# A change to a kernel

A Trainium2 kernel in raw Bass. Each change is traced through the code before it is run; then its result is given, and at the end why.

## The inputs

From the reference program:

~~~python
D_MODEL = 1024
BATCH = 1
SEQ = 512
DEPTH = 1
CHUNK = 64
MIX_WIDTH = D_MODEL
LRU_WIDTH = MIX_WIDTH // 2
ATT_WIDTH = MIX_WIDTH - LRU_WIDTH
LRU_BLOCKS = 8
LRU_BLOCK_W = LRU_WIDTH // LRU_BLOCKS
CONV_W = 4
LRU_C = 8.0
ATT_HEADS = 8
ATT_HEAD_DIM = ATT_WIDTH // ATT_HEADS
Q_BLOCK = 128
D_FF = -(-8 * D_MODEL // (3 * 256)) * 256
IN_COLS = 2 * LRU_WIDTH + 3 * ATT_WIDTH
EPS = 1e-6
GRID_W = 64
HEAD_DIM = 64
NA_HEADS = 8
NA_KH_MAX = 8
NA_KW = 16
NA_QBLK = 16
NA_BAND = 2 * NA_KW
NA_W = NA_HEADS * HEAD_DIM
GQA_HEADS = 8
GQA_KV_HEADS = 2
GQA_QBLK = 128
ROPE_THETA = 10000.0
GQA_Q_W = GQA_HEADS * HEAD_DIM
GQA_KV_W = GQA_KV_HEADS * HEAD_DIM
MEM_TOKENS = 256
MEM_HEADS = 4
MEM_HEAD_DIM = 128
MEM_W = MEM_HEADS * MEM_HEAD_DIM
N_BRANCH = 3
BRANCH_WIDTH = 512
GATE_W = N_BRANCH * D_MODEL
IN_W = 3 * NA_W + GQA_Q_W + 2 * GQA_KV_W + MEM_W + GATE_W
N_EXPERTS = 16
EC_CAPACITY_FACTOR = 2
D_FF_EXPERT = 1024
LN_EPS = 1e-5
RMS_EPS = 1e-6
NEG_INF = -1e30
def setup_inputs(seed=0):
    out = dict(first_inputs(seed))
    for name, value in second_inputs(seed + 1).items():
        if name != "x":
            out[name + "_2"] = value
    return out
def setup_inputs(seed=0):
    import zlib
    import numpy as np
    out = dict(_drawn_inputs(seed))
    spreads = {}
    factors = {'b_rg': 8.0,
     'b_ig': 8.0,
     'b_gate_2': 8.0,
     'na_rpb_2': 28.167,
     'gqa_q_gain_2': 8.0,
     'gqa_k_gain_2': 8.0,
     'ln2_b_2': 2.751}
    for name, (base, spread) in spreads.items():
        noise = np.random.default_rng([zlib.crc32(name.encode()), seed]).standard_normal(out[name].shape)
        drawn = base * np.exp(spread * noise) if base else spread * noise
        out[name] = __import__('jax').numpy.asarray(drawn.astype(out[name].dtype))
    for name, factor in factors.items():
        out[name] = (out[name] * factor).astype(out[name].dtype)
    return out
~~~

## The kernel

This version passes the check below. Parts that the changes do not touch are left out, as marked.

~~~python
from contextlib import ExitStack
import numpy as np
import concourse.bass as bass
from concourse import mybir
P = 128
S = 512
D = 1024
KT = D // P
TT = S // P
UC = 256
DFF = 2816
E = 16
CAP = 64
DFE = 1024
M = 256
QE = 4
# ... lines 17 to 21 left out
ALPHA = 2.0 ** 0.25
# ... lines 23 to 33 left out
V_GMIX, V_GFFN, V_CW, V_CB, V_BRG, V_BIG, V_LAM, V_GLRU, V_GATT, V_BG, V_GQ = 0, 8, 16, 32, 36, 40, 44, 48, 52, 56, 80
V_N = 80 + 128
V_GFIN = V_N
class Step:
    def __init__(self, kind, counts, after=None, kw=None, dst=None, src=None,
                 u=None, w=None, c0=0, K=KT, mode=None, evac=None, nt=S, row0=0, who=(), r0=0,
                 dh=None, dl=None, nf=0, T=TT, k0=0, cols=UC, scale=None, perm=False, f32=False, const=1.0, n0=0,
                 d=0, grow=None, rows=None,
                 att=None, h=0, half=0, n=0, hs=(), qt=(), nkt=(), a=None):
        self.kind, self.counts, self.after, self.kw, self.dst, self.src = kind, counts, after, kw, dst, src
        self.u, self.w, self.c0, self.K, self.mode, self.evac = u, w, c0, K, mode, evac
        self.nt, self.row0, self.who, self.r0 = nt, row0, who, r0
        self.dh, self.dl, self.nf, self.T, self.scale = dh, dl, nf, T, scale
        self.perm, self.f32, self.const, self.n0 = perm, f32, const, n0
        self.d, self.grow, self.rows = d, grow, rows
        self.k0, self.cols = k0, cols
        self.att, self.h, self.half, self.n, self.qt, self.nkt, self.a = att, h, half, n, qt, nkt, a
        self.hs = hs
        self.c = self.o = None
def number(plan):
    at = {}
    for st in plan:
        st.at = dict(at)
        for s, n in st.counts.items():
            at[s] = at.get(s, 0) + n
        st.end = dict(at)
    return at
def build(nc, x, w_in, w_out, w_ffn_in, w_ffn_out, mem, w_in2, w_memkv, w_branch, w_out2, w_router,
          w_gu, w_down, w_rg, w_ig, rows, rpb, vecs, consts, out):
    ctx = ExitStack()
    base = (nc.sbuf_base + 63) // 64 * 64
    def at(name, kb, shape, dt=F32):
        return nc.alloc_sbuf_tensor_at(name, shape, dt, offset=base + int(kb * 1024), align_bytes=32)
    def sem(name):
        return ctx.enter_context(nc.semaphore(name))
    XH = at("XH", 0, [P, KT, S], F32R)
    XL = at("XL", 16, [P, KT, S], F32R)
    YSQ = at("YSQ", 24, [P, 4, S])
    X2T = at("X2T", 0, [P, KT, S])
    WH = at("WH", 32, [P, 2, KT * UC], F32R)
    WL = at("WL", 48, [P, 2, KT * UC], F32R)
    AH = at("AH", 64, [P, KT, S], F32R)
    AL = at("AL", 80, [P, KT, S], F32R)
    XN = at("XN", 64, [P, TT, D])
# ... lines 78 to 95 left out
    GQT = at("GQT", 88, [P, TT, 512])
# ... lines 97 to 99 left out
    RAW = at("RAW", R0, [P, 2, KT * UC])
# ... lines 101 to 119 left out
    LNC = at("LNC", 180.9375, [P, 2, KT])
# ... lines 121 to 150 left out
    YHM = at("YHM", 40, [P, D], F32R)
# ... lines 152 to 172 left out
    ps = [ctx.enter_context(nc.psum_tensor(f"bank{i}", [P, 512], F32)) for i in range(8)]
    LIN, SB, TR, PV = ps[0:3], ps[3:5], ps[5:7], ps[7]
    TXB = [TR[0], TR[1], SB[0], SB[1]]
# ... lines 176 to 178 left out
    TX8 = [TR[0], TR[1], SB[0], SB[1], LIN[1], LIN[2], LIN[0], TR[0]]
# ... lines 180 to 183 left out
    names = """w_hi w_lo res evA evD act_hi act_lo tx_ps tx_hi tx_lo ms sd rc nrm conv gmm sig ysm w0_hi w0_lo
# ... lines 185 to 192 left out
    win_rpb = nc.dram_tensor("win_rpb", (16, 120, 48), F32, kind="Internal").ap()
    win_in = sem("win_in")
    rows2_in = sem("rows2_in")
    wr_in = sem("wr_in")
    lnc_in = sem("lnc_in")
    gfin_in = sem("gfin_in")
    late_in = sem("late_in")
    def wait(e, name, values, less=0):
        v = values.get(name, 0) - less
        if v > 0:
            e.wait_ge(s[name], v)
    plan = []
    units, results, txs = [], [], []
    narrow = []
    lin_of, prev_of = [], []
    def add(kind, counts, **kw):
        st = Step(kind, counts, **kw)
# ... lines 210 to 221 stand in the diff
            else:
                sh.append("act" if (r + len(units)) % 2 else "dve")
        counts = dict(w_hi=1, w_lo=1, res=nres, evA=sh.count("act"), evD=sh.count("dve"))
        if evac == "ffn":
            counts.update(act_hi=1, act_lo=1)
        if split:
            counts.update(res=split, evA=sh[:split].count("act"), evD=sh[:split].count("dve"))
        st = add("unit", counts, u=len(units), w=w, c0=c0, K=K, mode=mode, evac=evac, dst=dst, src=src,
                 nt=nt, row0=row0, who=sh, r0=len(results), k0=k0, cols=512 if mode == "wide" else UC, kw=kw)
        units.append(st)
        take_banks(st)
        st.now = range(split or nres)
        return st
    def rest(st, now=None):
        now = now or range(len(st.now), len(st.who))
        sh = [st.who[r] for r in now]
        more = add("rest", dict(res=len(sh), evA=sh.count("act"), evD=sh.count("dve")), a=st)
        more.now = now
        return more
    def in_two(*args, first=1, **kw):
        made = []
        return [lambda: made.append(unit(*args, split=first, **kw)), lambda: rest(made[0])]
    def in_parts(*args, parts, **kw):
        made = []
        def part(i):
            return lambda: rest(made[0], range(i, i + 1)) if i else made.append(unit(*args, split=1, **kw))
        return [part(i) for i in range(parts)]
    def take_banks(st):
        for r in range(len(st.who)):
            b = (len(results) if not lin_of else lin_of[-1] + 1) % (2 if narrow else 3)
            prev_of.append(max((i for i, c in enumerate(lin_of) if c == b), default=None))
            lin_of.append(b)
            results.append((st, r))
    def tx(src, dh, dl, nf, T, scale=None, perm=False, f32=False, const=1.0, **kw):
        st = add("tx", dict(tx_ps=nf, tx_hi=nf, tx_lo=0 if f32 else nf), src=src, dh=dh, dl=dl, nf=nf,
                 T=T, scale=scale, perm=perm, f32=f32, const=const, n0=len(txs), kw=kw)
        txs.extend([st] * nf)
        return st
    def tx_bank(st, f):
        if "six" not in st.kw:
            return TXB[(st.n0 + f) % 4]
        return (*TXB, PV, LIN[(st.kw["six"] + 2) % 3])[f % 6]
    def tx_before(st, f):
        return st.n0 + f - (6 if "six" in st.kw else 4)
    def rms(src, dst, d, grow=None, **kw):
        return add("rms", dict(sd=TT, rc=TT, nrm=TT), src=src, dst=dst, d=d, grow=grow, kw=kw)
    atts = []
    def attention(kind, heads, halves, fill, after):
        n = heads * halves
        mine = []
        narrow.append(True)
        def s_step(i):
            h, half = divmod(i, halves)
            if kind == "stick":
                half = halves - 1 - half
            a = add("S", dict(qk=2), att=kind, h=h, half=half, n=len(atts), after=after(i), r0=len(results))
            a.counts.update(dict(e_ab=2) if kind == "stick" else dict(mx=2))
            if kind != "mem":
                a.hs, a.qt = [2 * h, 2 * h + 1], [half, half]
            else:
                a.hs, a.qt = [h, h], [2 * half, 2 * half + 1]
            a.nkt = [half + 1] * 2 if kind == "stick" else [4, 4] if kind == "gqa" else [2, 2]
            a.keyed = keyed[i // 8] if kind == "stick" else nak0 if kind == "na" and i < 8 else a.after
# ... lines 285 to 292 left out
        def fill_step(i):
            for f in fill.get(i, ()):
# ... lines 295 to 309 left out
    win, win2 = w_in[0], w_in2[0]
    def memk(j):
        return lambda: unit(w_memkv[0], UC * j, KT, "F", "copy", dst=lambda r: MKT[:, 2 * j + r, :], src="m", nt=M)
    def memv(j):
        return lambda: unit(w_memkv[0], 512 + UC * j, KT, "T", "copy", dst=lambda r: MV[:, :, UC * j:UC * j + UC],
                            src="m", nt=M)
    rms(X, XN, D, ready=x_in)
    tx(XN, XH, XL, KT, TT, scale=V_GMIX, feeds="x", by_token=True)
    for j in range(2):
        unit(win, UC * j, KT, "F", "copy", dst=lambda r, j=j: LX[:, 2 * j + r, 3:])
        if j == 0:
            lxu = plan[-1]
            tx(MEMT[:, :, 0:4 * P], MH[:, 0:4, :], ML[:, 0:4, :], 4, 2, landed=(mem_in, 16), feeds="m")
            add("conv", dict(conv=1), after=lxu, half=0)
            add("lprep", dict(lexp=1, lgl=1))
    add("conv", dict(conv=1), after=plan[-1], half=1)
    tx(MEMT[:, :, 4 * P:8 * P], MH[:, 4:8, :], ML[:, 4:8, :], 4, 2, landed=(mem_in, 16), feeds="m")
    def lg(j):
        return unit(win, 512 + UC * j, KT, "F", "copy", dst=lambda r: LG[:, 2 * j + r, :])
# ... lines 329 to 334 left out
    def made(args, kw, now):
        return unit(*args, **kw) if now else (args, kw)
    def queries(j, now=True):
        return made((win, 1024 + UC * j, KT, "F", "scaled"), dict(dst=lambda r: QT[:, 2 * j + r, :], scale=0.125), now)
    def keys(j, now=True):
        return made((win, 1536 + UC * j, KT, "F", "copy"), dict(dst=lambda r: KTT[:, 2 * j + r, :]), now)
    def vals(j, now=True):
        return made((win, 2048 + UC * j, KT, "T", "copy"),
                    dict(dst=lambda r: VT[:, 2 * r:2 * r + 2, UC * j:UC * j + UC]), now)
    qkv, keyed = [], []
    add("ahead", {}, u=len(units) + 1)
    add("lroot", dict(lsq=2, lin=1), after=lgu)
# ... lines 347 to 352 left out
    def norm_sum():
        st = add("lnorm", dict(res=1, evA=1, lrs=1), after=qkv[1], who=["act"], r0=len(results))
        take_banks(st)
    def out_half(j, h, unit=unit, **kw):
        return unit(w_out[0], 512 * j, 4, "wide", "accX", src=("xl", "ya")[h], row0=512 * h, part=h, **kw)
    def halves(part):
        return in_two(*part[0], **part[1])
    q1, k1, v1 = (halves(f(1, False)) for f in (queries, keys, vals))
    fill = {0: [q1[0]], 1: [q1[1]], 2: [k1[0]], 3: [lambda: keyed.append(k1[1]())], 4: [v1[0]],
            5: [lambda: qkv.append(v1[1]())],
            6: [lambda: add("lsquare", dict(ysq=1), after=qkv[1]), lambda: add("lsum", dict(ysm=1)), memk(0)],
            7: [lambda: add("lsplit", dict(yhi=4, ylo=4), after=qkv[1])], 8: [memk(1), norm_sum],
            **dict(zip((9, 10, 12, 13, 14, 15, 16, 17),
                       ([f] for j in range(2) for f in out_half(j, 0, in_parts, parts=TT))))}
    stick_last = attention("stick", 4, 4, fill, lambda i: qkv[i // 8])
    add("asum", dict(ass=1, asq=1, arc=1, rat=1), after=stick_last)
    add("gains", {})
    for j in range(2):
        out_half(j, 1)
    rms(X, XN, D, after=plan[-1])
    memv(0)()
    tx(XN, XH, XL, KT, TT, scale=V_GFFN, feeds="x", six=lin_of[-1])
    for f0, nf in ((0, 8), (8, 8), (16, 6)):
        for f in range(f0, f0 + nf):
            unit(w_ffn_in[0], P * f, KT, "F", "ffn", f=f - f0)
        for k0 in (0, 4):
            for j in range(2):
                last = f0 + k0 + 4 >= 22 and j == 1
                made = unit(w_ffn_out[0], 512 * j, min(4, nf - k0), "wide", "accX", src="a", k0=k0,
                            row0=P * (f0 + k0), later=max(0, nf - k0 - 4), split=2 * last, lows_later=last)
                if last:
                    add("ahead", {}, u=len(units))
                    rest(made)
    fin = rms(X, XN, D, after=plan[-1], out=True)
    mem_last = memv(1)()
    tx(XN, XH, XL, KT, TT, scale=V_GFIN, feeds="x", six=lin_of[-1])
    def naq(j):
        return (win2, UC * j, KT, "F", "naq"), dict(dst=lambda r: QT[:, 2 * j + r, :])
    def nak(j, evac="copy"):
        return (win2, 512 + UC * j, KT, "F", evac), dict(dst=lambda r: KTT[:, 2 * j + r, :], scale=1.0)
    def nav(j):
        return (win2, 1024 + UC * j, KT, "T", "copy"), dict(dst=lambda r: VN[:, 2 * r:2 * r + 2, UC * j:UC * j + UC])
    def gqm(j):
        return (win2, 2304 + UC * j, KT, "F", "scaled"), dict(dst=lambda r: QM[:, 2 * j + r, :], scale=float(P) ** -0.5)
    def gate_home(g, j):
        return MG[:, 2 * j:2 * j + 2, :] if g == 0 else GT[(2 * g + j // 2 - 2) % 3][:, j % 2, :, :]
    def gate(g, j):
        return (win2, 2816 + D * g + UC * j, KT, "F", "gate"), dict(g=g, j=j)
    def branch(g, j):
        return (w_branch[0, g], UC * j, 4, "F", "branch"), dict(src=f"y{g}", g=g, j=j)
    def whole(part):
        args, kw = part
        return unit(*args, **kw)
    def pieces_of(*parts):
        return [f for args, kw in parts for f in in_two(*args, **kw)]
    bands = []
# ... lines 409 to 415 stand in the diff
            bias = add("bias", {})
    kvu = [unit(win2, 2048, KT, "T", "copy", dst=lambda r: KVT[:, 2 * r:2 * r + 2, :], split=1)]
    def rope_tile(t):
        add("rope", dict(rope=1, rxn=1, rope_p=1), half=t, after=kvu[t // 2])
    rope_tile(0)
    kvu.append(rest(kvu[0]))
    naq0 = pieces_of(naq(0))
    naq0[0]()
    rope_tile(1)
    naq0[1]()
    add("ahead", {}, u=len(units) + 1)
    nak0 = pieces_of(nak(0, "scaled"))
    nak0[0]()
    rope_tile(2)
    nak0 = nak0[1]()
    add("ahead", {}, u=len(units) + 1)
    rope_tile(3)
    narrow.append(True)
# ... lines 434 to 445 left out
    tx(GQT, QG, None, 4, TT, f32=True, const=0.125, loose=True)
    gqm_parts[0]()
    gq = tx(KVT, KG, None, 2, TT, f32=True, twice=True, loose=True)
    gqm_parts[1]()
    small = pieces_of(gqm(1), branch(0, 0), gate(1, 2), branch(0, 1), gate(1, 3), branch(0, 2), gate(2, 0),
                      branch(0, 3), gate(2, 1))
    gl = attention("gqa", 4, 4, {i: [f] for i, f in enumerate(small)}, lambda i: gq)
    b0_last = units[-1]
    small = pieces_of(branch(1, 0), branch(1, 1), gate(2, 2), branch(1, 2), branch(1, 3), gate(2, 3))
# ... lines 455 to 458 left out
    for j in range(4):
        whole(branch(2, j))
# ... lines 461 to 470 left out
    for k0 in (0, 4):
        for j in range(2):
            unit(w_out2[0], 512 * j, 4, "wide", "accX" if k0 else "mixX", k0=k0, row0=P * k0,
                 later=KT - k0 - 4)
    last_mix = plan[-1]
    ln1 = add("ln", dict(ms=TT, sd=TT, rc=TT - 1, t1A=TT - 1, t1D=1), after=plan[-1])
# ... lines 477 to 480 left out
    for st, r in results:
# ... lines 482 to 486 left out
    for st in txs:
# ... lines 488 to 490 left out
    SRC = {"x": (XH, XL), "xl": (XH[:, 0:4], XL[:, 0:4]), "ya": (YAH, YAL), "m": (MH, ML), "a": (AH, AL), "y0": (YH2, YL2), "y1": (YH3, YL3),
           "y2": (YH2, YL2)}
    def bank_free(e, st, n):
        if prev_of[n] is not None:
            evacuated(e, prev_of[n])
        if lin_of[n] == 2:
# ... lines 497 to 512 left out
    def pieces(a, b):
        bank = TR[b][:, :].rearrange("p (k q) -> p k q", k=2)
        if a.nkt[0] >= 2 * b + 2:
            return [(PT[:, 2 * b:2 * b + 2, :], bank)]
        return [(PT[:, 2 * b, :], bank[:, 0, :])]
# ... lines 518 to 526 left out
    def evacuated(e, n):
        a, d = res_shares[n]
        if a:
            e.wait_ge(s["evA"], a)
        if d:
            e.wait_ge(s["evD"], d)
    def score_bank_free(e, a, j):
        for n in range(a.r0 - 1, -1, -1):
            if ps[lin_of[n]] is score_bank(a, j):
                evacuated(e, n)
                break
        q = score_prev[2 * a.n + j]
        if q is not None:
            b = atts[q // 2]
            name = {"stick": "e_ab", "na": "mx"}.get(b.att)
            if name:
                e.wait_ge(s[name], b.at.get(name, 0) + q % 2 + 1)
            else:
                e.wait_ge(s["p"], q + 1)
    def shaped(st, bank):
        if st.mode == "F":
            return bank[:, :st.nt]
        if st.mode == "wide":
            return bank[:, :]
        return bank[:, :].rearrange("p (t c) -> p t c", t=2)
    def features(a):
        if a.att == "stick":
            q = slice(a.qt[0] * P, a.qt[0] * P + P)
            return PV[:, 0:P], YAH[:, a.h, q], YAL[:, a.h, q]
        hi, lo = (YH3, YL3) if a.att == "gqa" else (YH2, YL2)
        if a.att == "mem":
            q = slice(2 * a.half * P, 2 * a.half * P + 2 * P)
            return PV[:, 0:2 * P], hi[:, a.h, q], lo[:, a.h, q]
        if a.att == "gqa":
            q = slice(a.half * P, a.half * P + P)
            return PV[:, 0:P], hi[:, a.h, q], lo[:, a.h, q]
        hi, lo = (v[:, a.h, :].rearrange("p (r b c) -> p b c r", r=8, b=4)[:, a.half] for v in (hi, lo))
        return PV[:, 0:P].rearrange("p (c r) -> p c r", c=16), hi, lo
# ... lines 565 to 568 left out
    def rotate(engine, link, t, two, i, factors, op):
# ... lines 570 to 574 left out
        q = GQT[:, t, :].rearrange("p (h c) -> p h c", h=8)
# ... lines 576 to 585 left out
    GU = [LIN[0], LIN[1], LIN[2], PV]
    YB = [[LIN[2], PV] if g % 2 else SB for g in range(E // 2 - 2)] + [[LIN[2], PV], LIN[0:2]]
# ... lines 588 to 596 left out
    def ring_place(n):
        return place_of.get(n)
# ... lines 599 to 601 left out
    LAST = E // 2 - 1
# ... lines 603 to 695 left out
    def experts_act(act, chain):
# ... lines 697 to 701 left out
        for k in range(0, KT, 2):
            act.wait_ge(s["xt_ps"], k + 1)
            A(X2T[:, k, :], TX8[k][:, :], ACT.Identity, scale=LNC[:, 0, k:k + 1],
              bias=LNC[:, 1, k:k + 1]).then_inc(s["xtA"], 1)
        act.wait_ge(s["lgp"], 1)
        A(LGP[:, :], PV[:, :], ACT.Copy).then_inc(s["lgc"], 1)
# ... lines 708 to 719 left out
        A(LTR[:, :], CST[:, C_LT:C_LT + P], ACT.Identity, scale=-1.0,
          bias=CST[:, C_ONE:C_ONE + 1]).then_inc(s["rtok"], 1)
        A(ONR[:, :], ones, ACT.Copy).then_inc(s["rtok"], 1)
        def outputs(g):
# ... lines 724 to 726 left out
            dst = Y7 if g == LAST else YHM
            for h in range(2):
                if g == LAST:
                    act.wait_ge(row_half, h + 1)
                A(dst[:, 512 * h:512 * h + 512], YB[g][h][:, :], ACT.Copy, scale=GCOL[:, g:g + 1]).then_inc(yh, 1)
        def residual_rows(q):
            act.wait_ge(row1_ps, q + 1)
            A(LN1R[:, q // 2, 512 * (q % 2):512 * (q % 2) + 512], LIN[q % 2][:, :], ACT.Copy,
              scale=ALPHA).then_inc(spread1, 1)
# ... lines 736 to 742 left out
        def scaled(n):
            act.wait_ge(fct, n + 1)
            rows = X[:, n, :] if n < TT else ROW6[:, :]
            A(rows, rows, ACT.Copy, scale=ST[:, S_REC[n]:S_REC[n] + 1]).then_inc(s["ftn"], 1)
        def tokens(p, batches):
            for d in (2 * j + i for j in batches for i in range(2)):
                act.wait_ge(gth, KT * p + d + 1)
                bank = SB[d % 2][:, 0:QE * CAP]
                A(XS[p % 2][:, d, :, :], bank.rearrange("p (e c) -> p e c", e=QE), ACT.Identity,
                  scale=LNC[:, 0, d:d + 1], bias=LNC[:, 1, d:d + 1]).then_inc(xsc, 1)
# ... lines 753 to 758 left out
        def hidden(g):
            for i in range(2):
                act.wait_ge(tp, 2 * g + i + 1)
                bank = (LIN if g == LAST else TR)[i]
                A(HT[:, g % 2, 4 * i:4 * i + 4, :], bank[:, :].rearrange("p (f s) -> p f s", s=P),
# ... lines 764 to 804 left out
    def experts_dve(dve, chain):
        V, link = nc.vector, chain.link
# ... lines 807 to 811 left out
        lg = LIN[0][:, 0:TT * E].rearrange("p (t e) -> p t e", e=E)
# ... lines 813 to 835 left out
        least = LIN[1][:, 0:E].unsqueeze(1).to_broadcast([P, TT, E])
# ... lines 837 to 839 left out
        link(V.tensor_tensor(CSUM[:, :, :, :], LIN[2][:, 0:2 * TT * E].rearrange("p (s t e) -> p s t e", s=2, e=E),
# ... lines 841 to 849 left out
        def slot_columns(p):
# ... lines 851 to 853 left out
            for e in range(2):
                half = slice(CAP * e, CAP * e + CAP)
                gx = GX[half, :, :].rearrange("p j c -> p (j c)")
                c = 1 + QE * p + e
                ins = V.tensor_tensor(GCOL[half, 2 * p:2 * p + 2], gx[:, c:c + 37:36], gx[:, c + E:c + E + 37:36],
# ... lines 859 to 903 left out
        def centred(n, dst, src, gain):
            return V.scalar_tensor_tensor(dst, src, ST[:, S_MEAN[n]:S_MEAN[n] + 1], gain, ALU.subtract, ALU.mult)
# ... lines 906 to 967 left out
    def experts_pe(pe):
        T = nc.tensor
# ... lines 970 to 979 left out
        for name in ("evA", "evD"):
# ... lines 981 to 992 left out
        for k in range(KT):
            features_made(k)
            g = slice(32 * (k % 4), 32 * (k % 4) + 32)
            ins = T.matmul(PV[g, :], WR[:, k, :], X2T[:, k, :], start=k < 4, stop=k >= 4)
        ins.then_inc(s["lgp"], 1)
        pe.wait_ge(s["lgc"], 1)
        for t in range(TT):
            ins = T.matmul(LIN[0][:, E * t:E * t + E], LGP[:, t * P:t * P + P], SEL[:, :], start=True, stop=True)
# ... lines 1001 to 1007 left out
        for _ in range(29):
            T.matmul(LIN[0][:, :], X2H[:, 0, 0:P], X2H[:, 0, 0:S], start=True, stop=True)
        pe.wait_ge(s["top"], 1)
        T.transpose(LIN[1][:, 0:E], THR[0:E, :].to_broadcast([E, P]), ident[0:E, 0:E]).then_inc(s["ixp"], 1)
        pe.wait_ge(s["rtok"], 6)
        pe.wait_ge(s["top"], 2)
        sums = LIN[2][:, 0:2 * TT * E].rearrange("p (s t e) -> p s t e", s=2, e=E)
        T.matmul(LIN[2][:, 0:2 * TT * E], LTR[:, :], CHO[:, :, :, :].rearrange("p s t e -> p (s t e)"),
# ... lines 1016 to 1023 left out
        for _ in range(5):
            T.matmul(LIN[0][:, :], X2H[:, 0, 0:P], X2H[:, 0, 0:S], start=True, stop=True)
# ... lines 1026 to 1085 left out
        def hidden(g, scattered):
# ... lines 1087 to 1089 left out
            banks = LIN if g == LAST else TR
# ... lines 1091 to 1095 left out
        def spread_row(bank, first, landed):
            for h in range(2):
                r = first + h
                ins = T.matmul(bank[:, 256 * h:256 * h + 256], ident[0:16, r:r + 1].to_broadcast([16, P]), ROWS[:, :],
# ... lines 1100 to 1154 left out
        for n, (kind, x, c) in enumerate(order):
# ... lines 1156 to 1169 left out
            if c % 2:
# ... lines 1171 to 1179 left out
                if (kind, x) == ("D", LAST - 3) and c in (1, 5):
                    for h in range(2):
# ... lines 1182 to 1186 left out
                        spread_row(LIN[h], 4 * (c // 4) + 2 * h, row1_ps)
# ... lines 1188 to 1220 left out
    def _(sp):
        for t in range(TT):
            sp.dma_start(X[:, t, :], xv[t]).then_inc(x_in[t], 16)
        for st in plan:
            if st.kind == "unit":
# ... lines 1226 to 1230 left out
                dst = RAW[:, u % 2, :K * st.cols].rearrange("p (k c) -> p k c", c=st.cols)
                if st.evac == "ffn":
                    for g in range(2):
                        src = st.w[:, g * DFF + st.c0:g * DFF + st.c0 + P].rearrange("(k p) c -> p k c", p=P)
                        sp.dma_start(dst[:, :, g * P:g * P + P], src).then_inc(raw_in[u % 2], 16)
                else:
                    src = st.w[st.row0:st.row0 + K * P, st.c0:st.c0 + st.cols].rearrange("(k p) c -> p k c", p=P)
                    for h in range(2):
                        kk = slice(h * K // 2, (h + 1) * K // 2)
                        sp.dma_start(dst[:, kk, :], src[:, kk, :]).then_inc(raw_in[u % 2], 16)
# ... lines 1241 to 1247 left out
    def _(pool):
# ... lines 1249 to 1262 left out
        with nc.allow_non_contiguous_dma(reason="a column per partition"):
            pool.dma_start(VEC[:, V_GFIN:V_GFIN + KT], rows[0].rearrange("(k p) -> p k", p=P)).then_inc(gfin_in, 16)
# ... lines 1265 to 1267 left out
        for st in plan:
# ... lines 1269 to 1277 left out
            elif st.kind == "band":
                wait(pool, "evA", st.at)
                wait(pool, "evD", st.at)
                cols = slice(256 * st.half, 256 * st.half + 256)
                bs = (0, 8, 24, 32)[st.h]
                for b in range(2):
                    for a in range(2):
                        pool.dma_start(VB[(2 * b + a) * 32:(2 * b + a) * 32 + 32, st.h, :, cols],
                                       VN[a * 64 + bs:a * 64 + bs + 32, b::2, cols]).then_inc(s[f"band{st.half}"], 16)
            elif st.kind == "rope":
                t = st.half
# ... lines 1289 to 1316 left out
    def _(act):
# ... lines 1318 to 1326 left out
        def split_hi(u):
# ... lines 1328 to 1332 left out
            if u >= 2:
                act.wait_ge(s["res"], units[u - 1].r0)
# ... lines 1335 to 1338 left out
        def evacuate(st, now):
            if st.evac == "gate" and st.kw["g"] == 1 and st.kw["j"] < 2:
                act.wait_ge(s["band1"], 16 * 4 * 4)
            if st.evac == "gate" and st.kw["g"] == 0:
                wait(act, "rope", now.at)
                wait(act, "rope_p", now.at)
                wait(act, "res", mem_last.end)
            for r in now.now:
                n, who = st.r0 + r, st.who[r]
                bank = LIN[lin_of[n]]
                if st.evac == "ffn" and r == 1:
                    act.wait_ge(s["evD"], res_shares[n][1])
# ... lines 1351 to 1355 left out
                if st.evac == "ffn":
                    ins = A(FG[:, st.kw["f"] % 2, :], bank[:, :], ACT.Silu)
                elif st.evac == "gate":
                    wait(act, "evD", now.at)
                    ins = A(gate_home(st.kw["g"], st.kw["j"])[:, r, :], bank[:, :], ACT.Tanh, scale=0.5,
                            bias=vec(V_BG + 8 * st.kw["g"] + 2 * st.kw["j"] + r))
                elif st.evac == "naq":
                    ins = A(st.dst(r).rearrange("p (b c r) -> p r b c", b=4, c=16),
                            bank[:, :].rearrange("p (r b c) -> p r b c", r=8, b=4), ACT.Copy, scale=0.125)
                elif st.evac == "scaled":
                    ins = A(st.dst(r), bank[:, :], ACT.Copy, scale=st.kw["scale"])
                else:
                    ins = A(st.dst(r), shaped(st, bank), ACT.Copy)
                ins.then_inc(s["evA"], 1)
        def pre_scores(a):
# ... lines 1371 to 1373 left out
            for j in range(2):
# ... lines 1375 to 1378 left out
                A(SK[:, n % 2, j, :nk], score_bank(a, j)[:, :nk], ACT.Sigmoid, scale=-1.0)
                A(SE[:, n % 2, j, :nk], score_bank(a, j)[:, :nk], ACT.Sigmoid).then_inc(s["e_ab"], 1)
        def exponentials(a):
# ... lines 1382 to 1385 left out
            for j in range(2):
                nk = a.nkt[j] * P
                act.wait_ge(s["mx"], a.at.get("mx", 0) + j + 1)
# ... lines 1389 to 1392 left out
        for st in plan:
            k = st.kind
            if k == "unit":
# ... lines 1396 to 1399 left out
            elif k == "tx":
                for f in range(st.nf):
                    act.wait_ge(s["tx_ps"], st.n0 + f + 1)
                    src, dst = tx_bank(st, f)[:, :st.T * P], st.dh[:, f, :]
                    if "by_token" in st.kw:
                        src = ps[f][:, :]
                    scale = st.const if st.scale is None else vec(st.scale + f)
                    A(dst, src, ACT.Copy, scale=scale).then_inc(s["tx_hi"], 1)
                    if "by_token" in st.kw and f == KT // 2 - 1:
                        half = slice(KT // 2 * UC, KT * UC)
                        A(WH[:, 0, half], RAW[:, 0, half], ACT.Copy).then_inc(s["w_hi"], 1)
            elif k == "rms" and "ready" in st.kw:
                for t in range(TT):
                    act.wait_ge(st.kw["ready"][t], 16)
                    link(A(XN[:, t, :], st.src[:, t, :], ACT.Square, accum_out=ST[:, t:t + 1]))
                    if t == 0:
                        act.wait_ge(consts_in, 32)
                    A(ST[:, 4 + t:5 + t], ST[:, t:t + 1], ACT.Sqrt, scale=1.0 / st.d, bias=eps6).then_inc(s["sd"], 1)
                split_hi(0)
                act.wait_ge(vec_in, 16)
            elif k == "rms":
# ... lines 1421 to 1423 left out
                for t in range(TT):
                    wait(act, "evD", st.at, TT - 1 - t)
                    dump = (XN[:, t, :] if t == TT - 1 else
                            (PB[:, t, :, :] if t < 2 else PT[:, :, :]).rearrange("p a b -> p (a b)"))
                    link(A(dump, st.src[:, t, :], ACT.Square, accum_out=ST[:, t:t + 1]))
                    A(ST[:, 4 + t:5 + t], ST[:, t:t + 1], ACT.Sqrt, scale=1.0 / st.d, bias=eps6).then_inc(s["sd"], 1)
            elif k == "ln":
                for t in range(TT):
                    act.wait_ge(s["ms"], st.at.get("ms", 0) + t + 1)
                    A(ST[:, 4 + t:5 + t], ST[:, 97 + 2 * t:98 + 2 * t], ACT.Sqrt,
                      bias=CST[:, C_EPS5:C_EPS5 + 1]).then_inc(s["sd"], 1)
                    if t < TT - 1:
                        act.wait_ge(s["rc"], st.at.get("rc", 0) + t + 1)
                        A(X[:, t, :], X[:, t, :], ACT.Identity, scale=ST[:, 8 + t:9 + t],
# ... lines 1438 to 1443 left out
            elif k == "lgate":
                for c in range(4):
                    for w, dst in enumerate((LR, LI)):
                        act.wait_ge(s["gmm"], 2 * c + w + 1)
                        A(dst[:, c, :], (SB, TR)[c % 2][w][:, :], ACT.Sigmoid,
                          bias=vec((V_BRG, V_BIG)[w] + c)).then_inc(s["sig"], 1)
            elif k == "lprep":
                link(A(ST[:, 32:36], vec(V_LAM, 4), ACT.Abs))
                link(A(ST[:, 32:36], ST[:, 32:36], ACT.Exp, scale=-1.0))
                link(A(ST[:, 36:40], vec(V_LAM, 4), ACT.Relu, scale=-1.0))
                A(ST[:, 32:36], ST[:, 32:36], ACT.Ln, bias=one).then_inc(s["lexp"], 1)
            elif k == "ldecay":
# ... lines 1456 to 1458 left out
                for c in range(4):
                    A(LTH[:, c, :], LR[:, c, :], ACT.Tanh, scale=ST[:, 40 + c:41 + c])
                for c in range(4):
                    ins = A(LR[:, c, :], LR[:, c, :], ACT.Exp, scale=ST[:, 44 + c:45 + c])
                ins.then_inc(s["lt"], 1)
            elif k == "lroot":
                wait(act, "evA", st.after.end)
                wait(act, "evD", st.after.end)
# ... lines 1467 to 1469 left out
            elif k == "lsquare":
                act.wait_ge(s["lrec"], 1)
                wait(act, "res", st.after.end)
                A(YSQ[:, :, :], YL_[:, :, :], ACT.Square).then_inc(s["ysq"], 1)
            elif k == "lnorm":
                act.wait_ge(s["res"], st.r0 + 1)
                A(ST[:, 32:36], LIN[lin_of[st.r0]][:, 0:TT], ACT.Sqrt, scale=1.0 / 512, bias=eps6).then_inc(s["evA"], 1)
                act.preload_act_table_set("sigmoid_and_others")
            elif k == "lsplit":
                wait(act, "res", st.after.end)
                for c in range(4):
                    A(XH[:, c, :], YL_[:, c, :], ACT.Copy, scale=vec(V_GLRU + c)).then_inc(s["yhi"], 1)
            elif k == "rope":
                act.wait_ge(s["rms_q"], st.half + 1)
# ... lines 1484 to 1497 left out
            elif k == "asum":
                act.wait_ge(s["asq"], 1)
                A(ST[:, 36:40], ST[:, 124:128], ACT.Sqrt, scale=1.0 / 512, bias=eps6).then_inc(s["arc"], 1)
            elif k == "O" and st.a.att == "stick":
# ... lines 1502 to 1504 left out
                A(hi, src, ACT.Copy, scale=vec(V_GATT + st.a.h)).then_inc(s["ohi"], 1)
# ... lines 1506 to 1511 left out
            elif k == "msplit":
                wait(act, "evD", st.at)
                wait(act, "res", st.at)
                for f in range(st.n0, st.n0 + st.n):
                    A(XH[:, f, :], MG[:, f, :], ACT.Copy, scale=0.5).then_inc(s["ms_hi"], 1)
        experts_act(act, chain)
    @block.vector
    def _(dve):
        chain = Chain(dve, "dve_chain")
        link = chain.link
        V = nc.vector
# ... lines 1523 to 1536 left out
        def evacuate(st, now):
            for r in now.now:
                if st.who[r] != "dve":
                    continue
                n = st.r0 + r
                bank = LIN[lin_of[n]]
                dve.wait_ge(s["res"], n + 1)
                if st.evac in ("accX", "mixX"):
                    xs = X[:, r, st.c0:st.c0 + st.cols]
                if st.evac == "ffn":
                    f = st.kw["f"]
                    dve.wait_ge(s["evA"], res_shares[n][0])
                    V.tensor_tensor(FP[:, f % 2, :], bank[:, :], FG[:, f % 2, :], ALU.mult).then_inc(s["evD"], 1)
                    dve.wait_ge(s["evD"], res_shares[n][1])
                    dve.wait_ge(s["act_hi"], st.end["act_hi"])
                    V.tensor_tensor(AL[:, f, :], FP[:, f % 2, :], AH[:, f, :].bitcast(F32),
                                    ALU.subtract).then_inc(s["act_lo"], 1)
                elif st.evac == "accX":
                    dve.wait_ge(s["evD"], st.at["evD"])
                    if "part" in st.kw:
                        dve.wait_ge(s["rat" if st.kw["part"] else "lrs"], 1)
                        c = 32 + 4 * st.kw["part"] + r
                        V.scalar_tensor_tensor(xs, shaped(st, bank), ST[:, c:c + 1], xs, ALU.mult,
                                               ALU.add).then_inc(s["evD"], 1)
                        continue
                    V.tensor_tensor(xs, shaped(st, bank), xs, ALU.add).then_inc(s["evD"], 1)
                    if st.u >= last_mix.u - 1:
                        dve.wait_ge(s["evD"], res_shares[n][1])
                        c = 48 + 12 * r + 6 * (st is last_mix)
                        link(V.bn_stats(ST[:, c:c + 6], xs))
                    if st is last_mix:
                        V.bn_aggr(ST[:, 96 + 2 * r:98 + 2 * r], ST[:, 48 + 12 * r:60 + 12 * r].rearrange(
# ... lines 1569 to 1574 stand in the diff
                elif st.evac == "branch":
                    dve.wait_ge(s["evA"], now.at["evA"])
                    m, g = MG[:, 2 * st.kw["j"] + r, :], gate_home(st.kw["g"], st.kw["j"])[:, r, :]
                    if st.kw["g"] == 0:
                        V.scalar_tensor_tensor(m, g, 1.0, bank[:, :], ALU.add, ALU.mult).then_inc(s["evD"], 1)
                    else:
                        link(V.scalar_tensor_tensor(g, g, 1.0, bank[:, :], ALU.add, ALU.mult))
                        V.tensor_tensor(m, m, g, ALU.add).then_inc(s["evD"], 1)
                else:
                    V.tensor_copy(st.dst(r), shaped(st, bank)).then_inc(s["evD"], 1)
        def deviation(t):
            dve.wait_ge(s["sd"], ln1.at.get("sd", 0) + t + 1)
            link(V.reciprocal(ST[:, 8 + t:9 + t], ST[:, 4 + t:5 + t]))
            V.tensor_scalar(ST[:, 12 + t:13 + t], ST[:, 96 + 2 * t:97 + 2 * t], ST[:, 8 + t:9 + t], -1.0,
                            ALU.mult, ALU.mult).then_inc(s["rc"], 1)
        def weights(a):
            n, v = a.n, [0, 0]
# ... lines 1592 to 1651 left out
        def rope(st):
            H = 10
            xn, t12, _ = rope_views()
            wait(dve, "evA", st.after.end)
            wait(dve, "evD", st.after.end)
            t = st.half
            if t:
                dve.wait_ge(s["rope_p"], t)
            q = GQT[:, t, :].rearrange("p (h c) -> p h c", h=8)
# ... lines 1661 to 1677 left out
        for st in plan:
            k = st.kind
            if k == "unit":
                if not st.kw.get("lows_later"):
# ... lines 1682 to 1687 left out
            elif k == "tx" and not st.f32:
                for f in range(st.nf):
# ... lines 1690 to 1693 left out
                    if st.scale is None:
                        ins = V.tensor_tensor(lo, src, hi, ALU.subtract)
                    else:
                        ins = V.scalar_tensor_tensor(lo, src, vec(st.scale + f), hi, ALU.mult, ALU.subtract)
                    ins.then_inc(s["tx_lo"], 1)
                    if "by_token" in st.kw and f == KT // 2 - 1:
                        half = slice(KT // 2 * UC, KT * UC)
                        dve.wait_ge(s["w_hi"], 1)
                        V.tensor_tensor(WL[:, 0, half], RAW[:, 0, half], WH[:, 0, half].bitcast(F32),
                                        ALU.subtract).then_inc(s["w_lo"], 1)
            elif k == "rms" and "ready" in st.kw:
                for t in range(TT):
# ... lines 1706 to 1708 left out
                    V.tensor_scalar(XN[:, t, :], X[:, t, :], ST[:, 8 + t:9 + t], None, ALU.mult).then_inc(s["nrm"], 1)
# ... lines 1710 to 1712 left out
            elif k == "rms":
                if st is fin:
                    dve.wait_ge(gfin_in, 16)
                for t in range(TT):
# ... lines 1717 to 1720 left out
                    V.tensor_scalar(st.dst[:, t, :], st.src[:, t, :], r, None, ALU.mult).then_inc(s["nrm"], 1)
            elif k == "grow":
                dve.wait_ge(rows_in, 16)
                for t in range(TT):
                    V.tensor_tensor(X[:, t, :], XN[:, t, :], GFIN[:, :], ALU.mult).then_inc(s["grown"], 1)
            elif k == "ln":
                wait(dve, "evD", st.at)
# ... lines 1728 to 1736 left out
            elif k == "conv":
                wait(dve, "evA", st.after.end)
                wait(dve, "evD", st.after.end)
                if st.half == 0:
# ... lines 1741 to 1743 left out
                last = 2 * st.half + 1
# ... lines 1745 to 1782 left out
            elif k == "asum":
                dve.wait_ge(s["ass"], 1)
                V.tensor_reduce(ST[:, 124:128], PV[:, 256:272].rearrange("p (h t) -> p t h", h=4), AX,
# ... lines 1786 to 1788 left out
            elif k == "lsplit":
                for c in range(4):
                    dve.wait_ge(s["yhi"], c + 1)
                    V.scalar_tensor_tensor(XL[:, c, :], YL_[:, c, :], vec(V_GLRU + c), XH[:, c, :].bitcast(F32),
# ... lines 1793 to 1808 left out
            elif k == "msplit":
                for f in range(st.n0, st.n0 + st.n):
                    wait(dve, "ms_hi", st.at, st.n0 - f - 1)
                    V.scalar_tensor_tensor(XL[:, f, :], MG[:, f, :], 0.5, XH[:, f, :].bitcast(F32),
# ... lines 1813 to 1815 left out
    def _(pe):
        T = nc.tensor
        pe.wait_ge(consts_in, 32)
        def product(st, now):
# ... lines 1820 to 1831 left out
            if st.evac == "branch":
                wait(pe, "o", y_done[st.kw["g"]].end)
            i0 = plan.index(st)
            fresh = plan[i0 - 1] if i0 else None
            if fresh is not None and fresh.kind == "tx" and fresh.kw.get("feeds") == st.src:
                step_by = (s["tx_lo"], fresh.at.get("tx_lo", 0) + 1, fresh.kw.get("k0", 0))
            else:
                step_by = None
            if step_by is None:
                fed = [q for q in plan[:i0] if q.kind == "tx" and (q.dh is XHs or q.kw.get("feeds") == st.src)]
                if fed:
                    wait(pe, "tx_lo", fed[-1].end)
            else:
                wait(pe, "tx_lo", fresh.at)
            if st.u >= mix_first:
                wait(pe, "ms_lo", st.at, st.kw["later"])
            waited = set()
            def tile_there(k):
                if step_by and k not in waited and k >= step_by[2]:
                    waited.add(k)
                    pe.wait_ge(step_by[0], step_by[1] + k - step_by[2])
            for r in now.now:
                n = st.r0 + r
                bank = LIN[lin_of[n]]
                bank_free(pe, now, n)
                if st.mode == "F":
                    c = slice(P * r, P * r + P)
                    for k in range(st.K):
                        if st.u == 0 and k == KT // 2:
                            pe.wait_ge(s["w_lo"], 1)
                        tile_there(k)
                        hi, lo = XHs[:, k, :st.nt], XLs[:, k, :st.nt]
                        T.matmul(bank[:, :st.nt], wh[:, k, c], hi, start=k == 0, stop=False)
                        T.matmul(bank[:, :st.nt], wh[:, k, c], lo, start=False, stop=False)
                        ins = T.matmul(bank[:, :st.nt], wl[:, k, c], hi, start=False, stop=k == st.K - 1)
                elif st.mode == "wide":
                    t = slice(r * P, r * P + P)
                    for k in range(st.K):
                        tile_there(st.k0 + k)
                        hi, lo = XHs[:, st.k0 + k, t], XLs[:, st.k0 + k, t]
                        T.matmul(bank[:, :], hi, wh[:, k, :], start=k == 0, stop=False)
                        T.matmul(bank[:, :], hi, wl[:, k, :], start=False, stop=False)
                        ins = T.matmul(bank[:, :], lo, wh[:, k, :], start=False, stop=k == st.K - 1)
                else:
                    for i in range(2):
                        t = slice((2 * r + i) * P, (2 * r + i + 1) * P)
                        o = bank[:, i * UC:i * UC + UC]
                        for k in range(st.K):
                            tile_there(k)
# ... lines 1881 to 1907 left out
        def square_sum(a):
            c = 256 + 4 * a.h + a.qt[0]
            pe.wait_ge(s["sq"], a.n + 1)
            return T.matmul(PV[:, c:c + 1], SQ[:, :], ones[:, 0:1], start=True, stop=True)
# ... lines 1912 to 1920 left out
        for st in plan:
            k = st.kind
            if k == "unit":
# ... lines 1924 to 1926 left out
            elif k == "tx":
# ... lines 1928 to 1930 left out
                    pe.wait_ge(s["nrm"], t + 1)
                    for f in range(st.nf):
                        ins = T.transpose(ps[f][:, t * P:t * P + P], st.src[:, t, f * P:f * P + P], ident)
                        if t == TT - 1:
                            ins.then_inc(s["tx_ps"], 1)
                if "by_token" in st.kw:
                    continue
                for name in () if "loose" in st.kw else ("nrm", "o"):
                    wait(pe, name, st.at)
                wait(pe, "rope", st.at)
                wait(pe, "rope_p", st.at)
                banks_idle(st)
                wait(pe, "p", st.at)
                wait(pe, "e_ab", st.at)
                for f in range(st.nf):
                    bank = tx_bank(st, f)
                    if tx_before(st, f) >= st.n0:
                        hi, lo = tx_free[tx_before(st, f)]
                        pe.wait_ge(s["tx_hi"], hi)
                        if lo:
                            pe.wait_ge(s["tx_lo"], lo)
                    for t in range(st.T):
                        q = slice(t * P, t * P + P)
                        if "twice" in st.kw:
                            for half in (bank[0:64, q], bank[64:P, q]):
                                ins = T.matmul(half, st.src[:, t, f * 64:f * 64 + 64], ident, start=True, stop=True)
                            continue
                        ins = T.transpose(bank[:, q], st.src[:, t, f * P:f * P + P], ident)
                    ins.then_inc(s["tx_ps"], 1)
            elif k == "lgate":
                pe.wait_ge(bd_in, 64)
                pe.wait_ge(s["conv"], 2)
                banks_idle(st)
                for c in range(4):
                    for w in range(2):
                        if c >= 2:
                            pe.wait_ge(s["sig"], 2 * (c - 2) + w + 1)
                        T.matmul((SB, TR)[c % 2][w][:, :], BD[:, w, c, :], LC[:, c, :],
                                 start=True, stop=True).then_inc(s["gmm"], 1)
            elif k == "lnorm":
                pe.wait_ge(s["ysm"], 1)
                bank_free(pe, st, st.r0)
                for t in range(TT):
                    ins = T.matmul(LIN[lin_of[st.r0]][:, t:t + 1], YSQ[:, 0, t * P:t * P + P], ones[:, 0:1],
# ... lines 1975 to 1979 left out
            elif k == "S":
                wait(pe, "evA", st.keyed.end)
                wait(pe, "evD", st.keyed.end)
# ... lines 1983 to 1997 left out
            elif k == "O":
                a = st.a
                for name in ("band0", "band1", "evA", "evD"):
                    wait(pe, name, a.after.end)
# ... lines 2002 to 2004 left out
                for kt in range(a.nkt[0]):
                    first, last = kt == 0, kt == a.nkt[0] - 1
                    if a.att == "mem":
                        ins = T.matmul(PV[:, 0:2 * P], values(a, 0, kt), PT[:, kt, 0:2 * P], start=first, stop=last)
                        continue
                    for j in range(2):
                        ins = T.matmul(PV[64 * j:64 * j + 64, 0:P], values(a, j, kt), PT[:, kt, j * P:j * P + P],
# ... lines 2012 to 2062 left out
~~~

## The check

Each version is built for the chip and then run in the instruction-level simulator with its race detector on. The run must end, and the outputs must be finite and agree with the reference within bounds. A version can fail by a data race, a semaphore race, a deadlock, NaN or inf, wrong values, a read of memory that it has not written, or a refusal by the build. The simulator fills memory that was never written with NaN and refuses most reads of bytes that still belong to an earlier tile.

## Change 1, to the kernel above

~~~diff
--- before.py
+++ after.py
@@ -210,12 +210,12 @@
         plan.append(st)
         return st
     def unit(w, c0, K, mode, evac, dst=None, src="x", nt=S, row0=0, k0=0, split=0, **kw):
-        nres = {"F": 2, "T": nt // 256, "wide": TT}[mode]
+        nres = {"F": 2, "T": nt // 256, "wide": nt // P}[mode]
         sh = []
         for r in range(nres):
             if evac == "ffn":
                 sh.append("act" if r == 0 else "dve")
-            elif evac in ("accX", "mixX", "branch"):
+            elif evac in ("accX", "mixX", "branch", "onto"):
                 sh.append("dve")
             elif evac in ("gate", "naq", "scaled"):
                 sh.append("act")
@@ -409,7 +409,8 @@
     def na_band():
         bands.append(add("band", {f"band{len(bands) // 4}": 16 * 4}, half=len(bands) // 4, h=len(bands) % 4))
     for j in range(2):
-        unit(win2, 1536 + UC * j, KT, "T", "copy", dst=lambda r, j=j: GQT[:, 2 * r:2 * r + 2, UC * j:UC * j + UC])
+        half = unit(win2, 1536, 4, "wide", "onto" if j else "copy", dst=lambda r: GQT[:, r, :], k0=4 * j, row0=512 * j,
+                    base=half if j else None)
         if j == 0:
             add("grow", dict(grown=TT))
             save = add("save", dict(saved=16))
@@ -1569,6 +1570,9 @@
                             "p (i c) -> p i c", i=2)).then_inc(s["ms"], 1)
                         if r < TT - 1:
                             deviation(r)
+                elif st.evac == "onto":
+                    evacuated(dve, st.kw["base"].r0 + r)
+                    V.tensor_tensor(st.dst(r), shaped(st, bank), st.dst(r), ALU.add).then_inc(s["evD"], 1)
                 elif st.evac == "mixX":
                     dve.wait_ge(xre_in, 16)
                     V.scalar_tensor_tensor(xs, xs, ALPHA, shaped(st, bank), ALU.mult, ALU.add).then_inc(s["evD"], 1)
~~~

### Trace

1. Hunks in order.
   - `nres` for "wide" becomes `nt // P`; with nt=512 that is 4, equal to TT.
   - "onto" joins the kinds whose shares are all "dve".
   - The two GQA query units change from "T", K=8, 256 columns to "wide", K=4, 512 columns. j=0 uses "copy", k0=0, row0=0. j=1 uses "onto", k0=4, row0=512, base=first unit. They touch GQT, RAW/WH/WL, XH/XL, the LIN banks, `res`, `evA` and `evD`.
   - The DVE gains a branch that waits for the base result and adds the bank to GQT.

2. Shapes. One unit stages K*cols = 4*512 = 2048 words, the same as KT*UC = 8*256. The weight source is `st.w[st.row0:st.row0 + K * P, st.c0:st.c0 + st.cols]`: rows 0..511 then 512..1023, columns 1536..2047. The matmul takes `XHs[:, st.k0 + k, t]`, so tiles 0..3 then 4..7. The two products sum to the full contraction. `dst(r)` is GQT[:, r, :], [P, 512], and `shaped` gives [P, 512] for "wide". This closes.

3. Counts. Each unit now has 4 results instead of 2. `counts` comes from `sh`, and `take_banks` loops over `st.who`, so results, bank numbers and shares follow. The number of units is unchanged, so the weight slots u % 2 keep their order.

4. Can the add read GQT before the copy lands? For r=0, 1, 2 and 3, `evacuated(dve, st.kw["base"].r0 + r)` waits on evA and evD up to the shares of that base result. If ACT copied it, evA orders it. If DVE copied it, the evD wait supplies the semaphore that the Trainium skill ("VectorE: DVE Perf Modes") requires for a same-engine read after write. The dve branch waits for `res` n+1 before reading PSUM. One operand is in PSUM and one in SBUF, both fp32, with SBUF output: legal for VectorE.

5. Does the first unit read its features in time? The plan entry before j=0 is `tx(XN, XH, XL, KT, TT, scale=V_GFIN, feeds="x", six=lin_of[-1])`, so `step_by` is (tx_lo, at+1, 0). `tile_there(st.k0 + k)` gives tx_lo of at+1 through at+4 for k=0..3. Those tiles are ready. For j=1 the previous entry is `save` or another non-tx step, so `wait(pe, "tx_lo", fed[-1].end)` covers all eight. Reads of XH and XL close.

6. What else did the per-tile wait protect? The tx places f=0..3 in TXB, f=4 in PV, and f=5 in `LIN[(st.kw["six"] + 2) % 3]`; f=6 and f=7 return to TXB[0] and TXB[1]. Let six = L, the bank of the last result of `memv(1)`. No narrow section is open in this stretch if the earlier one ended, as the third-bank formula supposes. Then the first query unit gets r=0 in (L+1)%3, r=1 in (L+2)%3, r=2 in L, r=3 in (L+1)%3. So r=1 writes the bank that holds transposed feature 5.

7. Before the change, r=0 walked k=0..7 and waited for tx_lo at+8, so feature 5 had been read by ACT (`A(dst, src, ...)`) and DVE (`scalar_tensor_tensor(lo, src, ...)`) before r=1 started. Now r=0 walks only k=0..3 and stops at tx_lo at+4. For r=1, `waited` already holds 0..3, so no further wait is issued.

8. Do the waits inside tx cover it? f=6 waits for the release of f=0, and f=7 for that of f=1. The loop waits for nothing about f=5. tx_lo at+4 says only that the lo part of f=3 is done. The first matmul of r=1, `start=k == 0`, can therefore overwrite the bank while ACT and DVE have yet to read f=5.

9. Does `bank_free` cover it? It calls `evacuated(e, prev_of[n])`, which names the previous LIN result in that bank, not the transpose. It has a further branch for `lin_of[n] == 2`, whose body is left out. The bank may be number 2: after stick there are 8+1+44+48+1 = 102 results, a multiple of 3, so L equals the bank at the end of stick attention, 0 or 1 under the narrow rule. The exact value depends on omitted lines. Nothing printed makes that branch wait on tx_hi or tx_lo; `score_bank_free` compares LIN banks with score banks, so the branch may concern scores. No printed line closes the suspicion.

10. The skill page "PSUM — Partial Sum Buffer" says that TensorE writing a bank and quadrant while ScalarE or VectorE reads it is a collision that the hardware does not arbitrate. PE program order puts the matmul after the transpose only, not after its readers.

11. Remaining places: the later banks shift by four results, but `prev_of`, `score_bank_free` and `res_shares` are computed from the lists. The second unit begins after a full tx_lo wait. GQT lies in AL's old bytes, and the copies wait for `res` of matmuls that follow the last FFN matmul on PE. Nothing more found.

12. Forecast: the split of K removes the only printed wait between the readers of feature 5 and result r=1 of the first query unit. An unordered PSUM write against ACT and DVE reads should be reported first; wrong values would only follow from it. The residual doubt is the omitted branch of `bank_free`.

Verdict before the run: it fails with a data race (chance of passing: 17 in 100).

### Result

The version failed with a data race.

~~~text
PsumBankConflict: PSUM bank conflict (core 0): PE WRITE(bank2) and the earlier Activation READ(bank2) both use PSUM bank 2, partitions 0-31, and nothing orders them: the earlier instruction is Activation instruction #311 and engine PE is only synchronized with Activation instructions through #309.
Prior Instruction I-1820 : ACT Activation wait:S[tx_ps]>=30 out=[dt.float32r@XH_49_set+2560:[[4096, 128], [1, 512]]] in=[dt.float32@bank2_set:[[512, 128], [1, 512]], 0, dt.float32@VEC_125_set+213:[[216, 128], [1, 1]], 0] func=ActivationFunctionType.Copy  update:S[tx_hi]++1
Current Instruction I-8918 :  PE Matmult wait:S[p]>=32 out=[dt.float32@bank2_set:[[512, 128], [1, 512]]] in=[dt.float32r@WH_53_set:[[4096, 128], [1, 512]], dt.float32r@XH_49_set+128:[[4096, 128], [1, 128]]] start_tensor_calc=True stop_tensor_calc=False tile_size=(128, 128) tile_position=(0, 0) 
~~~

## Trying a fix

Steps 6 to 8 found it. Activation `I-1820`, waiting `tx_ps` 30 and writing `XH` at +2560 (5 * 512), is feature 5's read of bank2; PE `I-8918`, with `XH` at +128, is r=1, k=0. A `tx_lo` wait before r=1 supplies the order.

~~~diff
--- before.py
+++ after.py
@@ -1871,4 +1871,6 @@
                 elif st.mode == "wide":
                     t = slice(r * P, r * P + P)
+                    if step_by and r == 1:
+                        wait(pe, "tx_lo", fresh.end)
                     for k in range(st.K):
                         tile_there(st.k0 + k)
~~~

`fresh.end` counts all eight `tx_lo` increments. Each follows the DVE read of its bank and the `tx_hi` half it subtracts, so feature 5 has been read by both engines before r=1 writes. Result r=0 uses another bank. All eight transposes precede the wait on PE and need nothing from r=1, so no deadlock arises. The remaining risk is the bank numbers shifted by four results, and left-out lines that relied on the old order. Chance of passing: 80 in 100.

The patched version passed the check.

The run confirms that the `tx_lo` wait before r=1 closes the reported fault and that no second one shows; the patched version was not run on a chip. The patch cures the fault and keeps the split. `fresh.end` also waits for features 6 and 7, which r=1 does not need, so that overlap is given up. A `tile_there(5)` call at the same place would wait only through feature 5.

## Why change 1 failed

The deciding rule comes from the PSUM page: a TensorE write and a ScalarE or VectorE access to one bank and quadrant must be ordered. Before the change, the K=8 loop of r=0 ordered them through its per-tile `tx_lo` waits. On a chip the missing order can do harm in two ways. If the two accesses overlap, the page reports an error and wrong reads. If the matmul writes first, the later read takes its product in place of feature 5. Neither was tried on a chip.

The trace in hindsight. Steps 6 to 8 decided it, and they hold. The sum 8+1+44+48+1 = 102 in step 9 recounts correctly. Step 9 left open whether the unprinted branch of `bank_free` orders the readers. The message settles that it does not: the matmul waits on `p`, and PE is synchronized only through Activation #309, short of #311. The reported bank2 makes L equal to 0, one of the two values that step 9 allowed, and agrees with the three-bank rotation of step 6. The DVE read of feature 5, named in step 12, is not in the message; the added wait on `tx_lo` covers it.

To carry over. When a unit's K loop is shortened, list what its per-tile waits also protected, especially PSUM banks lent to a preceding transpose, and check each later result that reuses such a bank.
